# Earlier head preparation in the attention loop, per-tile waits ahead of the first FFN and projection matmuls, and an earlier reload of x

A Trainium2 kernel in raw Bass, reviewed for correctness before it was run.

## The reference

~~~python
import math
import jax, jax.numpy as jnp
from jax import lax
import numpy as np
D_MODEL = 1024
BATCH = 1
SEQ = 128
DEPTH = 1
DEC_BATCH = 1
DEC_SEQ = 1024
PAST_LEN = 128
GRID_W = 64
D_MIX = D_MODEL
N_HEADS_A = 4
HEAD_DIM_A = 64
V_DIM_A = 2 * HEAD_DIM_A
D_ATTN = N_HEADS_A * V_DIM_A
D_RG = D_MIX - D_ATTN
RG_BLOCKS = 8
RG_BLOCK_W = D_RG // RG_BLOCKS
RG_C = 8.0
CONV_W = 4
CONV_PAD_LEFT = 2
D_FF = 2816
N_MOD = 9
D_IN = 3 * D_ATTN + 2 * D_RG
ROPE_BASE = 10000.0
QBLOCK = 128
EPS = 1e-6
kernel_name = 'hymba_diffattn_rglru_macaron_dit_step'
def _rmsnorm(x, g):
    xf = x.astype(jnp.float32)
    y = xf * lax.rsqrt(jnp.mean(xf * xf, axis=-1, keepdims=True) + EPS)
    return (y * g.astype(jnp.float32)).astype(x.dtype)
def _swiglu(h, w_gate, w_up, w_down):
    return (jax.nn.silu(h @ w_gate) * (h @ w_up)) @ w_down
def _rope_2d(x):
    S = x.shape[1]
    rows = S // GRID_W
    row = jnp.repeat(jnp.arange(rows), GRID_W)
    col = jnp.tile(jnp.arange(GRID_W), rows)
    n_freq = HEAD_DIM_A // 4
    inv_freq = ROPE_BASE ** (-jnp.arange(n_freq, dtype=jnp.float32) / n_freq)
    def rot(xh, pos):
        ang = pos.astype(jnp.float32)[:, None] * inv_freq[None, :]
        cos = jnp.cos(ang)[None, :, None, None, :].astype(x.dtype)
        sin = jnp.sin(ang)[None, :, None, None, :].astype(x.dtype)
        x1, x2 = xh[..., :n_freq], xh[..., n_freq:]
        return jnp.concatenate([x1 * cos - x2 * sin, x1 * sin + x2 * cos], axis=-1)
    half = HEAD_DIM_A // 2
    return jnp.concatenate([rot(x[..., :half], row), rot(x[..., half:], col)], axis=-1)
def _diff_attention(q, k, v, lam):
    B, Sq = q.shape[0], q.shape[1]
    nblk = Sq // QBLOCK
    scale = HEAD_DIM_A ** -0.5
    qb = jnp.moveaxis(q.reshape(B, nblk, QBLOCK, N_HEADS_A, 2, HEAD_DIM_A), 1, 0)
    def block(qi):
        s = jnp.einsum('bqhmd,bkhmd->bhmqk', qi, k, preferred_element_type=jnp.float32) * scale
        p = jax.nn.softmax(s, axis=-1)
        pd = p[:, :, 0] - lam * p[:, :, 1]
        return jnp.einsum('bhqk,bkhv->bqhv', pd.astype(v.dtype), v)
    o = lax.map(block, qb)
    return jnp.moveaxis(o, 0, 1).reshape(B, Sq, N_HEADS_A, V_DIM_A)
def _dwconv(x, w, b):
    S = x.shape[1]
    xp = jnp.pad(x, ((0, 0), (CONV_PAD_LEFT, CONV_W - 1 - CONV_PAD_LEFT), (0, 0)))
    return sum(xp[:, j:j + S] * w[j] for j in range(CONV_W)) + b
def _combine(e1, e2):
    a1, b1 = e1
    a2, b2 = e2
    return a1 * a2, a2 * b1 + b2
def _rglru_dir(xc, w_r, b_r, w_i, b_i, lam, h0, reverse):
    B, S, _ = xc.shape
    xf = xc.astype(jnp.float32)
    xblk = xf.reshape(B, S, RG_BLOCKS, RG_BLOCK_W)
    r = jax.nn.sigmoid(jnp.einsum('bsnc,ncd->bsnd', xblk, w_r.astype(jnp.float32)).reshape(B, S, D_RG) + b_r.astype(jnp.float32))
    i = jax.nn.sigmoid(jnp.einsum('bsnc,ncd->bsnd', xblk, w_i.astype(jnp.float32)).reshape(B, S, D_RG) + b_i.astype(jnp.float32))
    log_a = -RG_C * r * jax.nn.softplus(-lam.astype(jnp.float32))
    a = jnp.exp(log_a)
    bx = jnp.sqrt(-jnp.expm1(2.0 * log_a)) * (i * xf)
    h0 = h0.astype(jnp.float32)
    if reverse:
        bx = bx.at[:, -1].add(a[:, -1] * h0)
    else:
        bx = bx.at[:, 0].add(a[:, 0] * h0)
    _, h = lax.associative_scan(_combine, (a, bx), reverse=reverse, axis=1)
    h_last = h[:, 0] if reverse else h[:, -1]
    return h, h_last
def _rglru(xr, xg, p, l, h0):
    xc = _dwconv(xr, p['conv_w'][l], p['conv_b'][l])
    hf, hf_last = _rglru_dir(xc, p['rg_w_r'][l, 0], p['rg_b_r'][l, 0], p['rg_w_i'][l, 0], p['rg_b_i'][l, 0], p['rg_lambda'][l, 0], h0[:, 0], False)
    hb, hb_last = _rglru_dir(xc, p['rg_w_r'][l, 1], p['rg_b_r'][l, 1], p['rg_w_i'][l, 1], p['rg_b_i'][l, 1], p['rg_lambda'][l, 1], h0[:, 1], True)
    y = ((hf + hb) * jax.nn.gelu(xg.astype(jnp.float32))).astype(xr.dtype)
    return y, jnp.stack([hf_last, hb_last], axis=1).astype(xr.dtype)
def _layer(x, c, p, l, ctx):
    B, S, _ = x.shape
    mod = jax.nn.silu(c) @ p['w_mod'][l] + p['b_mod'][l]
    mod = mod.reshape((-1, 1, N_MOD * D_MODEL))
    sh1, sc1, g1, sh2, sc2, g2, sh3, sc3, g3 = jnp.split(mod, N_MOD, axis=-1)
    ng = p['norm_g'][l]
    h = _rmsnorm(x, ng[0]) * (1.0 + sc1) + sh1
    x = x + g1 * 0.5 * _swiglu(h, p['ffn_w_gate'][l, 0], p['ffn_w_up'][l, 0], p['ffn_w_down'][l, 0])
    h = _rmsnorm(x, ng[1]) * (1.0 + sc2) + sh2
    proj = h @ p['w_in'][l]
    q, k, v, xr, xg = jnp.split(proj, [D_ATTN, 2 * D_ATTN, 3 * D_ATTN, 3 * D_ATTN + D_RG], axis=-1)
    q = q.reshape(B, S, N_HEADS_A, 2, HEAD_DIM_A)
    k = k.reshape(B, S, N_HEADS_A, 2, HEAD_DIM_A)
    v = v.reshape(B, S, N_HEADS_A, V_DIM_A)
    lp = p['diff_lambda'][l].astype(jnp.float32)
    lam_init = 0.8 - 0.6 * math.exp(-0.3 * l)
    lam = jnp.exp(jnp.sum(lp[0] * lp[1])) - jnp.exp(jnp.sum(lp[2] * lp[3])) + lam_init
    if ctx is None:
        k_all, v_all = k, v
        h0 = jnp.zeros((B, 2, D_RG), jnp.float32)
    else:
        k_ctx, v_ctx, h0 = ctx
        q = _rope_2d(q)
        k = _rope_2d(k)
        k_all = jnp.concatenate([k, k_ctx.reshape(B, -1, N_HEADS_A, 2, HEAD_DIM_A).astype(k.dtype)], axis=1)
        v_all = jnp.concatenate([v, v_ctx.astype(v.dtype)], axis=1)
    o = _diff_attention(q, k_all, v_all, lam)
    o = _rmsnorm(o, p['subln_g'][l]) * (1.0 - lam_init)
    rg, h_last = _rglru(xr, xg, p, l, h0)
    mix = jnp.concatenate([o.reshape(B, S, D_ATTN), rg], axis=-1) @ p['w_out'][l]
    x = x + g2 * mix
    h = _rmsnorm(x, ng[2]) * (1.0 + sc3) + sh3
    x = x + g3 * 0.5 * _swiglu(h, p['ffn_w_gate'][l, 1], p['ffn_w_up'][l, 1], p['ffn_w_down'][l, 1])
    return x, k.reshape(B, S, N_HEADS_A, 2 * HEAD_DIM_A), v, h_last
def setup_inputs(seed: int = 0) -> dict:
    key = jax.random.key(seed)
    ks = jax.random.split(key, 32)
    f32 = jnp.float32
    nrm = lambda kk, shape, s: jax.random.normal(kk, shape, f32) * s
    a0 = jax.random.uniform(ks[24], (DEPTH, 2, D_RG), f32, 0.9, 0.999)
    return {
        'x_prompt': nrm(ks[0], (BATCH, SEQ, D_MODEL), 1.0),
        'x_sample': nrm(ks[1], (DEC_BATCH, DEC_SEQ, D_MODEL), 1.0),
        'cache_attn_k': nrm(ks[2], (DEC_BATCH, DEPTH, PAST_LEN, N_HEADS_A, 2 * HEAD_DIM_A), 1.0),
        'cache_attn_v': nrm(ks[3], (DEC_BATCH, DEPTH, PAST_LEN, N_HEADS_A, V_DIM_A), 1.0),
        'state_rglru': nrm(ks[4], (DEC_BATCH, DEPTH, 2, D_RG), 0.5),
        'c': nrm(ks[5], (DEC_BATCH, D_MODEL), 1.0),
        'c_ctx': nrm(ks[6], (D_MODEL,), 1.0),
        'norm_g': 1.0 + nrm(ks[7], (DEPTH, 3, D_MODEL), 0.01),
        'w_mod': nrm(ks[8], (DEPTH, D_MODEL, N_MOD * D_MODEL), D_MODEL ** -0.5),
        'b_mod': nrm(ks[9], (DEPTH, N_MOD * D_MODEL), 0.01),
        'ffn_w_gate': nrm(ks[10], (DEPTH, 2, D_MODEL, D_FF), D_MODEL ** -0.5),
        'ffn_w_up': nrm(ks[11], (DEPTH, 2, D_MODEL, D_FF), D_MODEL ** -0.5),
        'ffn_w_down': nrm(ks[12], (DEPTH, 2, D_FF, D_MODEL), D_FF ** -0.5),
        'w_in': nrm(ks[13], (DEPTH, D_MODEL, D_IN), D_MODEL ** -0.5),
        'w_out': nrm(ks[14], (DEPTH, D_MIX, D_MODEL), D_MIX ** -0.5),
        'diff_lambda': nrm(ks[15], (DEPTH, 4, HEAD_DIM_A), 0.1),
        'subln_g': 1.0 + nrm(ks[16], (DEPTH, V_DIM_A), 0.01),
        'conv_w': nrm(ks[17], (DEPTH, CONV_W, D_RG), CONV_W ** -0.5),
        'conv_b': nrm(ks[18], (DEPTH, D_RG), 0.01),
        'rg_w_r': nrm(ks[19], (DEPTH, 2, RG_BLOCKS, RG_BLOCK_W, RG_BLOCK_W), RG_BLOCK_W ** -0.5),
        'rg_b_r': nrm(ks[20], (DEPTH, 2, D_RG), 0.01),
        'rg_w_i': nrm(ks[21], (DEPTH, 2, RG_BLOCKS, RG_BLOCK_W, RG_BLOCK_W), RG_BLOCK_W ** -0.5),
        'rg_b_i': nrm(ks[22], (DEPTH, 2, D_RG), 0.01),
        'rg_lambda': jnp.log(a0) - jnp.log1p(-a0),
        'final_g': 1.0 + nrm(ks[23], (D_MODEL,), 0.01),
    }
def reference(x_prompt, x_sample, cache_attn_k, cache_attn_v, state_rglru, c, c_ctx,
              norm_g, w_mod, b_mod, ffn_w_gate, ffn_w_up, ffn_w_down, w_in, w_out,
              diff_lambda, subln_g, conv_w, conv_b, rg_w_r, rg_b_r, rg_w_i, rg_b_i,
              rg_lambda, final_g):
    p = dict(norm_g=norm_g, w_mod=w_mod, b_mod=b_mod, ffn_w_gate=ffn_w_gate, ffn_w_up=ffn_w_up,
             ffn_w_down=ffn_w_down, w_in=w_in, w_out=w_out, diff_lambda=diff_lambda,
             subln_g=subln_g, conv_w=conv_w, conv_b=conv_b, rg_w_r=rg_w_r, rg_b_r=rg_b_r,
             rg_w_i=rg_w_i, rg_b_i=rg_b_i, rg_lambda=rg_lambda)
    xp = x_prompt
    k_list, v_list, h_list = [], [], []
    for l in range(DEPTH):
        xp, k_l, v_l, h_l = _layer(xp, c_ctx, p, l, None)
        k_list.append(k_l)
        v_list.append(v_l)
        h_list.append(h_l)
    y_prompt = _rmsnorm(xp, final_g)
    new_cache_attn_k = jnp.stack(k_list, axis=1)
    new_cache_attn_v = jnp.stack(v_list, axis=1)
    new_state_rglru = jnp.stack(h_list, axis=1)
    xs = x_sample
    for l in range(DEPTH):
        xs, _, _, _ = _layer(xs, c, p, l, (cache_attn_k[:, l], cache_attn_v[:, l], state_rglru[:, l]))
    y_sample = _rmsnorm(xs, final_g)
    return (y_prompt, y_sample, new_cache_attn_k, new_cache_attn_v, new_state_rglru)
_drawn_inputs = setup_inputs
def setup_inputs(seed=0):
    import zlib
    import numpy as np
    out = dict(_drawn_inputs(seed))
    spreads = {}
    factors = {'cache_attn_k': 36.832,
     'cache_attn_v': 32.208,
     'state_rglru': 13.732,
     'norm_g': 5.923,
     'b_mod': 2.69,
     'subln_g': 200.0,
     'conv_b': 13.313,
     'rg_b_r': 48.387,
     'rg_b_i': 35.796,
     'final_g': 197.181}
    for name, (base, spread) in spreads.items():
        noise = np.random.default_rng([zlib.crc32(name.encode()), seed]).standard_normal(out[name].shape)
        drawn = base * np.exp(spread * noise) if base else spread * noise
        out[name] = __import__('jax').numpy.asarray(drawn.astype(out[name].dtype))
    for name, factor in factors.items():
        out[name] = (out[name] * factor).astype(out[name].dtype)
    return out
~~~

## The kernel before

This version passed the check below.

Parts that the change does not touch are left out, as marked.

~~~python
import math
from contextlib import ExitStack
import numpy as np
import concourse.bass as bass
from concourse import mybir
F32 = mybir.dt.float32
F32R = mybir.dt.float32r
ACT = mybir.ActivationFunctionType
ALU = mybir.AluOpType
AX = mybir.AxisListType
P = 128
D = 1024
KT = D // P
CTX = 128
LAT = 1024
T = CTX + LAT
CH = 384
NC = T // CH
FF = 2816
FT = FF // P
NG = FT // 2
NH = 4
DH = 64
RGT = 4
NB_MOD = 18
PRE = NB_MOD - NG
SLOTS = 5
EPS = 1e-6
KEY_TILES = [1] + [9] * 8
GROUP0 = [0] + [1 + 3 * t for t in range(9)]
GROUPS = GROUP0[9]
MIX_ORDER = (4, 5, 6, 7, 0, 1, 2, 3)
LAM_INIT = 0.8 - 0.6 * math.exp(0.0)
KEYS = T + 128
GRID_W = 64
XC = (0, 7)
# ... lines 37 to 42 left out
def build(nc, a, out):
    ctx = ExitStack()
    with ctx:
        def sem(name):
            return ctx.enter_context(nc.semaphore(name))
        def sb(name, shape, dt=F32, stack=ctx):
            return stack.enter_context(nc.sbuf_tensor("sb_" + name, shape, dt))
# ... lines 50 to 123 left out
        xd = nc.dram_tensor("x_spilled", [KT, P, T], F32, kind="Internal").ap()
        ps = ctx.enter_context(nc.psum_tensor("ps", [P, 8, 512], F32))
# ... lines 126 to 201 left out
        SMALLS = ((cin[:], "c"), (bmod[:], "bmod"), (ng[:], "ng"), (fg[:], "fg"), (convw[:], "convw"),
                  (convb[:], "convb"), (gbias[:], "gbias"), (glam[:, 0], "glam"), (h0[:], "h0"),
                  (subg[:], "subg"), (sel[:], "sel"))
        N_SMALL = 16 * len(SMALLS)
        N_ACST = 16 * 6
        FIRST = {"g0": 3, "u0": 4}
# ... lines 208 to 218 left out
        def stats_bank(z, c):
            return 4 + c if z == 0 else 7
        def first(z, item):
            if z == 0:
# ... lines 223 to 226 left out
        def alone(eng):
            eng.sem_inc(passed[eng is nc.vector], 1)
        @blk.sync
        def _(sp):
            def load_raw(slot, n, src):
                sp.wait_ge(raw_used[slot], n + 1)
                sp.dma_start(raw[:, slot], src).then_inc(raw_full[slot], 16)
            def ffn_loads(z, i, last):
                if z == 0:
                    for q in range(4):
# ... lines 237 to 240 left out
                load_raw(*nth(z, "d1", i), a["w_down"][i * 2 + (z * FT + 1)])
                if not last:
                    load_raw(*nth(z, "g0", i), a["w_gate"][i * 2 + (z * FT + 2)])
                    load_raw(*nth(z, "u0", i), a["w_up"][i * 2 + (z * FT + 2)])
            for dst, name in SMALLS:
                sp.dma_start(dst, a[name]).then_inc(smalls, 16)
            for k in range(KT):
                sp.dma_start(x[:, k], a["x"][k]).then_inc(xin[k], 16)
            for b in range(PRE):
                if b == 4:
                    load_raw(*first(0, "g0"), a["w_gate"][0])
                    load_raw(*first(0, "u0"), a["w_up"][0])
                sp.dma_start(stage[b][:], a["w_mod"][b].rearrange("q p n -> p q n")).then_inc(staged[b], 16)
            with sp.Fori(0, NG - 1) as i:
                ffn_loads(0, i, False)
            ffn_loads(0, NG - 1, True)
            load_raw(0, used_in[0], a["w_in"][0])
            load_raw(1, used_in[1], a["w_in"][1])
            sp.wait_ge(ffn[0]["x"], 3 + NG * NC * KT)
            for k in range(KT):
                sp.dma_start(xd[k], x[:, k]).then_inc(spilled, 16)
            sp.wait_ge(nrm[1]["h"], NC * KT)
            sp.dma_start(gw, a["gw"]).then_inc(gw_in, 16)
            for e in range(2, 8):
                load_raw(e % 2, used_in[e % 2] + e // 2, a["w_in"][e])
# ... lines 266 to 268 left out
            load_raw(1, used_in[1] + 4, a["w_in"][9])
            sp.wait_ge(rg_out, RGT)
            sp.dma_start(out["h"], hout[:]).then_inc(outs, 16)
            for dst, name in ((cosT, "cos"), (sinT, "sin"), (vc, "vc"), (ident, "ident")):
                sp.dma_start(dst[:], a[name]).then_inc(acst, 16)
            sp.dma_start(kc[:], a["kc"].rearrange("h p t -> p h t")).then_inc(acst, 16)
            sp.dma_start(dl[:].rearrange("p a b -> p (a b)"), a["dl"].partition_broadcast(P)).then_inc(acst, 16)
            with sp.Fori(0, 3) as i:
                for f in range(2):
                    load_raw(f, i + (used_in[f] + 5), a["w_in"][i * 2 + (10 + f)])
            sp.wait_ge(v_ev, 18)
            sp.dma_start(out["v"], v[:, 0]).then_inc(outs, 16)
            sp.wait_ge(m_ev, 6 + 16 * NC)
            sp.dma_start(out["k"].rearrange("h p t -> p h t"), x[:, 4:8, 0:CTX]).then_inc(outs, 16)
            load_raw(0, used_wo[0], a["w_out"][0])
            load_raw(1, used_wo[1], a["w_out"][1])
            sp.wait_ge(outs, 48)
            sp.wait_ge(spilled, 16 * KT)
            sp.wait_ge(pp_lo, NH * 5)
            for k in range(KT):
                sp.dma_start(x[:, k], xd[k]).then_inc(xback, 16)
            with sp.Fori(0, 3) as i:
                for f in range(2):
                    load_raw(f, i + (used_wo[f] + 1), a["w_out"][i * 2 + (2 + f)])
            load_raw(*first(1, "g0"), a["w_gate"][FT])
            load_raw(*first(1, "u0"), a["w_up"][FT])
            with sp.Fori(0, NG - 1) as i:
                ffn_loads(1, i, False)
            ffn_loads(1, NG - 1, True)
            for c in range(NC):
                for k in range(KT):
                    sp.wait_ge(y_done, c * KT + k + 1)
                    sp.dma_start(out["y"][k, :, chunk(c)], x[:, k, chunk(c)]).then_inc(y_out, 16)
            sp.wait_ge(y_out, 16 * NC * KT)
        @blk.tensor
        def _(pe):
            for z in range(2):
                pe.sem_inc(ffn[z]["u"], 6)
                pe.sem_inc(ffn[z]["d"], 24)
            def three(o, wH, wL, xH, xL, begin, end):
                pe.matmul(o, wH, xH, start=begin, stop=False)
                pe.matmul(o, wH, xL, start=False, stop=False)
                return pe.matmul(o, wL, xH, start=False, stop=end)
            def stats(z, c, tiles=range(KT)):
                for k in tiles:
                    pe.wait_ge(nrm[z]["sq"], c * KT + k + 1)
                    if k == 0 and c > 0 and z > 0:
                        pe.wait_ge(nrm[z]["sd"], c)
                    pe.matmul(ps[:, stats_bank(z, c), 0:CH], ones[:], tmp[:, k % 2], start=k == 0,
                              stop=k == KT - 1).then_inc(nrm[z]["sq_used"], 1)
            def mod_partial(src, used):
                for kk in range(2):
                    for q in range(4):
                        m = pe.matmul(ps[32 * q:32 * q + 32, 7, :], cs[:, 2 * q + kk, :], src[:, q, kk * 512:(kk + 1) * 512],
                                      start=kk == 0, stop=kk == 1, tile_position=(0, 32 * q))
                        if kk == 1 and q == 3:
                            m.then_inc(mod_prod, 1)
                        elif kk == 1 and used:
                            m.then_inc(raw_used[q], 1)
            def mod_total():
                for n in range(4):
                    m = pe.matmul(ps[:, 7, 2 * n:2 * n + 2], modp[:, n * P:(n + 1) * P], sel[:], start=True, stop=True)
                m.then_inc(mod_sum, 1)
            def mod_block(b):
                if b < PRE:
                    pe.wait_ge(staged[b], 16)
                else:
                    mod_raw_full(b - PRE)
                if b:
                    pe.wait_ge(mod_done, b)
                mod_partial(stage[b] if b < PRE else raw, b >= PRE)
                pe.wait_ge(mod_copy, b + 1)
                mod_total()
# ... lines 342 to 350 left out
            for b in range(4):
                mod_block(b)
            def ffn_pe(z, i, between=None):
                s = ffn[z]
                last = isinstance(i, int) and i == NG - 1
                with_mod = z == 0 and between is None
                if with_mod:
                    mod_raw_full(i)
                    pe.wait_ge(mod_done, i + PRE)
                    mod_partial(raw, True)
                for f in range(2):
                    for c in range(NC):
                        b = (f * NC + c) % 2
                        o = i * 6 + (f * NC + c)
                        if c == 0:
                            for w in "gu":
                                slot, n = nth(z, f"{w}{f}", i)
                                pe.wait_ge(raw_used[slot], n + 2 if f else n)
                        pe.wait_ge(nrm[2 * z]["h"], (c + 1) * KT)
                        pe.wait_ge(s["silu"], o + 1)
                        for k in range(KT):
                            m = three(ps[:, b, 0:CH], guH[f][:, 0, k], guL[f][:, 0, k], hH[:, k, chunk(c)],
                                      hL[:, k, chunk(c)], k == 0, k == KT - 1)
                        m.then_inc(s["g"], 1)
                        pe.wait_ge(s["prod"], o + 1)
                        for k in range(KT):
                            m = three(ps[:, 2 + b, 0:CH], guH[f][:, 1, k], guL[f][:, 1, k], hH[:, k, chunk(c)],
                                      hL[:, k, chunk(c)], k == 0, k == KT - 1)
                        m.then_inc(s["u"], 1)
                        if with_mod and f == 0 and c == 0:
                            pe.wait_ge(mod_copy, i + (PRE + 1))
                            mod_total()
                        if between is not None and f == 0:
                            between(c)
                for w in ("d0", "d1"):
                    slot, n = nth(z, w, i)
                    pe.wait_ge(raw_used[slot], n + 2)
                for c in range(NC):
                    pe.wait_ge(s["hidlo"], i * 6 + (6 + c))
                    for t in range(KT):
# ... lines 391 to 395 left out
                        m.then_inc(s["d"], 1)
                        if last and c == 2:
                            stats(2 * z + 1, 1, (t,))
                    if last and c == 1:
                        if z == 0:
                            pe.wait_ge(mod_done, NB_MOD)
                        stats(2 * z + 1, 0)
            def first_mods(c):
                if c < 2:
                    mod_block(4 + 2 * c)
                    mod_block(5 + 2 * c)
            ffn_pe(0, 0, first_mods)
            with pe.Fori(1, NG - 1) as i:
                ffn_pe(0, i)
            ffn_pe(0, NG - 1)
            def in_chunk(e, c, o, slot_n):
                f = e % 2 if isinstance(e, int) else e[1]
                b = o % 6 if isinstance(o, int) else f * NC + c
                pe.wait_ge(raw_used[f], slot_n + 2)
                pe.wait_ge(nrm[1]["h"], (c + 1) * KT)
                pe.wait_ge(m_ev, o + 1)
                for k in range(KT):
                    m = three(ps[:, b, 0:CH], wiH[:, f, k * P:(k + 1) * P], wiL[:, f, k * P:(k + 1) * P],
                              hH[:, k, chunk(c)], hL[:, k, chunk(c)], k == 0, k == KT - 1)
                m.then_inc(m_ready, 1)
            def gates(j):
                pe.wait_ge(xc_ready, j + 1)
                for n in range(12):
                    c, g = n % NC, n // NC
                    w = slice((j * 4 + g) * DH, (j * 4 + g + 1) * DH)
                    if j * 12 + n >= 2:
                        pe.wait_ge(gate_ev, j * 12 + n - 1)
                    for r in (slice(0, DH), slice(DH, P)):
                        m = pe.matmul(ps[r, 6 + n % 2, 0:CH], gw[r, w], x[r, XC[j % 2], chunk(c)], start=True, stop=True,
                                      tile_position=(r.start, r.start))
                    m.then_inc(gate_ready, 1)
            for c in range(NC):
                for f in range(2):
                    in_chunk(f, c, 2 * c + f, used_in[f])
                if c == 0:
                    stats(1, NC - 1)
# ... lines 437 to 460 left out
            pe.wait_ge(v_ev, 18)
            with pe.Fori(0, 4) as i:
                for f in range(2):
                    for c in range(NC):
                        in_chunk((i, f), c, i * 6 + (24 + f * NC + c), i + (used_in[f] + 4))
            def scores(q, m):
                k0, k1 = (0, CTX) if q == 0 else (CTX, KEYS)
                r = slice(m * DH, (m + 1) * DH)
                for c in range(-(-(k1 - k0) // CH)):
                    w = min(CH, k1 - k0 - c * CH)
                    kk = slice(k0 + c * CH, k0 + c * CH + w)
                    for j, (A, B) in enumerate(((qH, kH), (qH, kL), (qL, kH))):
                        mm = pe.matmul(ps[:, 3 * m + c, 0:w], A[r, q * P:(q + 1) * P], B[r, kk],
                                       start=j == 0, stop=j == 2, tile_position=(m * DH, 0))
                mm.then_inc(s_ready, 1)
            def group(hd, t, g):
# ... lines 477 to 497 left out
            with pe.Fori(0, NH) as hd:
                pe.wait_ge(pp_lo, hd * 5 + 3)
                for n in range(11):
                    for m in range(2):
# ... lines 502 to 507 left out
                    if n == 2:
                        pe.wait_ge(pp_lo, hd * 5 + 5)
                    if n > 1:
                        values(hd, n - 2)
                    if 0 < n < 10:
                        group(hd, n - 1, 2)
            def out_chunk(i, c, between=None):
                for f in range(2):
                    pe.wait_ge(raw_used[f], i + (used_wo[f] + 2))
# ... lines 517 to 524 left out
            for c in range(NC):
                for hd in range(NH):
                    n = c * NH + hd
                    pe.wait_ge(o_nrm, n + 1)
                    if n >= 2:
                        pe.wait_ge(mix_lo, (n - 2) // NH * KT + RGT + (n - 2) % NH + 1)
                    for k in range(3):
                        m = pe.transpose(ps[:, 6 + n % 2, k * P:(k + 1) * P], v[:, c * 3 + k, hd * P:(hd + 1) * P],
# ... lines 533 to 551 left out
        def _(act):
# ... lines 553 to 555 left out
            act.sem_inc(o_ss, 1)
            def cast(dst, slot, n, free=None):
                act.wait_ge(raw_full[slot], n * 16 + 16)
                if free is not None:
                    act.wait_ge(*free)
                act.activation(dst, raw[:, slot], ACT.Copy).then_inc(w_hi, 1)
            def squares(z, c, ready, tiles=range(KT)):
                s = nrm[z]
# ... lines 564 to 575 left out
            def h_hi(z, c, tiles=range(KT)):
                s = nrm[z]
                for k in tiles:
                    act.wait_ge(s["hf"], c * KT + k + 1)
                    for cond, b, e in conds(c):
                        m = act.activation(hH[:, k, b:e], tmp[:, 2 + k % 2, b - c * CH:e - c * CH], ACT.Identity,
                                           bias=mod[:, 3 * z * KT + k, cond:cond + 1])
                    m.then_inc(s["hi"], 1)
            def norm(z, ready):
                squares(z, 0, ready)
# ... lines 586 to 621 left out
            for b in range(6, PRE + 1):
                mod_evac(b, b == PRE)
            def ffn_act(z, i, last, with_mod=True):
                s = ffn[z]
                def hidden(f, c):
# ... lines 627 to 655 left out
            norm(1, lambda c, k: (ffn[0]["x"], 3 + (NG - 1) * 24 + c * KT + k + 1))
            def in_evac(dst, o):
                act.wait_ge(m_ready, o + 1)
                act.activation(dst, ps[:, o % 6, 0:CH], ACT.Copy).then_inc(m_ev, 1)
            for c in range(NC):
                for f in range(2):
# ... lines 662 to 672 left out
            act.wait_ge(spilled, 16 * KT)
            act.wait_ge(nrm[1]["h"], NC * KT)
            for j in range(RGT):
                if j:
# ... lines 677 to 693 left out
                if j < 2:
                    for e in (4 + 2 * j, 5 + 2 * j):
                        for c in range(NC):
                            in_evac(xg[:, e - 4, chunk(c)], e * NC + c)
                            if e % 2 == 0 and c == 1:
                                roots()
                        if e < 6:
                            cast(wiH[:, e % 2], e % 2, e // 2 + 1 + used_in[e % 2])
                        else:
                            cast(wiH[:, e - 6], e - 4, used_in[e - 4])
                else:
                    for t in range(9):
                        v_evac((j - 2) * 9 + t)
                        if t == 3:
                            roots()
                    for kk in range(2):
                        if j == 2:
                            cast(wiH[:, kk], 2 + kk, used_in[2 + kk] + 1)
                        else:
                            cast(wiH[:, kk], kk, used_in[kk] + 4)
            for j in range(RGT):
                act.activation(xg[:, j], xg[:, j], ACT.Gelu_apprx_tanh).then_inc(gelu, 1)
            act.wait_ge(rg_y, RGT)
            def qk_pair(i, last):
                for f in range(2):
                    for c in range(NC):
                        act.wait_ge(m_ready, i * 6 + (24 + f * NC + c + 1))
                        alone(act)
                        act.activation(x[:, i * 2 + f, chunk(c)], ps[:, f * NC + c, 0:CH], ACT.Copy).then_inc(m_ev, 1)
                    if not last:
                        cast(wiH[:, f], f, i + (used_in[f] + 5))
            with act.Fori(0, 3) as i:
                qk_pair(i, False)
            qk_pair(3, True)
            act.wait_ge(m_ev, 6 + 48)
            act.wait_ge(m_ready, 48)
            for e in range(2):
                cast(wiH[:, e], e, used_wo[e])
            act.wait_ge(acst, N_ACST)
            act.wait_ge(lam_p, 1)
            act.activation(lams[:, 2:4], lams[:, 0:2], ACT.Exp).then_inc(lam_e, 1)
            def p_hi(hd, t, g):
                w = min(3, KEY_TILES[t] - 3 * g)
                if w > 0:
                    act.wait_ge(t_ready, hd * GROUPS + (GROUP0[t] + g + 1))
                    act.activation(pTH[:, t % 2, 3 * g:3 * g + w].rearrange("p k n -> p (k n)"), ps[:, 6, 0:w * P],
                                   ACT.Copy).then_inc(t_hi, 1)
            def exps(hd, n, m):
                act.wait_ge(mx_ready, hd * 18 + (2 * n + m + 1))
                if n == 0:
                    src, dst = ps[:, 3 * m, 0:CTX], pr[:, 0, m, 0:CTX]
                else:
                    src = ps[:, 3 * m:3 * m + 3, 0:CH]
                    dst = pr[:, n % 2, m].rearrange("p (c t) -> p c t", c=NC)
                act.activation(dst, src, ACT.Exp, bias=nmx[:, n % 2, m:m + 1],
                               accum_out=sums[:, n % 3, m:m + 1]).then_inc(e_done, 1)
            act.wait_ge(roped, KT)
            with act.Fori(0, NH) as hd:
                act.activation(kH[:, 0:T], x[:, hd + 4], ACT.Copy).then_inc(pp_hi, 1)
                act.activation(kH[:, T:KEYS], kc[:, hd], ACT.Copy).then_inc(pp_hi, 1)
                act.activation(qH[:], x[:, hd], ACT.Copy, scale=DH ** -0.5).then_inc(pp_hi, 1)
                act.activation(vHL[:, 0:9, 0], v[:, :, bass.ds(hd * P, P)], ACT.Copy).then_inc(pp_hi, 1)
                act.activation(vHL[:, 9, 0], vc[:, bass.ds(hd * P, P)], ACT.Copy).then_inc(pp_hi, 1)
                for n in range(12):
                    for m in range(2):
                        if 0 < n < 10:
                            p_hi(hd, n - 1, m)
                        if n < 9:
                            exps(hd, n, m)
                    if 2 <= n < 11:
                        t = n - 2
                        act.wait_ge(o_ready, hd * 9 + (t + 1))
                        act.wait_ge(o_done, hd * 9 + (t + 1))
                        act.activation(tmp[:, t % 2, 0:P], ps[:, 7, 0:P], ACT.Copy,
                                       scale=rec[:, t % 3, 0:1]).then_inc(o_half, 1)
                    if 0 < n < 10:
                        p_hi(hd, n - 1, 2)
                    if n >= 3:
                        t = n - 3
                        act.wait_ge(o_done, hd * 9 + (t + 3))
                        act.wait_ge(o_ss, hd * 9 + (t + 1))
                        alone(act)
                        act.activation(tmp[:, 2, 0:P], v[:, t, bass.ds(hd * P, P)], ACT.Square,
                                       accum_out=ss[:, hd, t:t + 1]).then_inc(o_ss, 1)
            act.wait_ge(o_ss, 1 + NH * 9)
            act.activation(ss[:], ss[:], ACT.Sqrt, bias=eps[:, 0:1], scale=1.0 / P).then_inc(o_sd, 1)
            for c in range(NC):
                for k in MIX_ORDER:
                    if k < NH:
                        n = c * NH + k
                        act.wait_ge(ot_ready, n + 1)
                        act.activation(hH[:, k, chunk(c)], ps[:, 6 + n % 2, 0:CH], ACT.Copy,
                                       scale=subg[:, 0:1]).then_inc(mix_hi, 1)
                    else:
                        act.activation(hH[:, k, chunk(c)], xr[:, k - 4, chunk(c)], ACT.Copy).then_inc(mix_hi, 1)
            with act.Fori(0, 3) as i:
                for f in range(2):
                    cast(wiH[:, f], f, i + (used_wo[f] + 1), (w_ready, i * 6 + (5 + f)))
            act.wait_ge(mix_lo, NC * KT)
            for j, w in enumerate(("g0", "u0")):
                cast(guH[0][:, j].rearrange("p k n -> p (k n)"), *first(1, w))
            norm(2, lambda c, k: (w_x, 6 + 18 + 2 * c + (k - 5 if k > 5 else 0)))
            with act.Fori(0, NG - 1) as i:
                ffn_act(1, i, False)
            ffn_act(1, NG - 1, True)
            norm(3, lambda c, k: (ffn[1]["x"], 3 + (NG - 1) * 24 + c * KT + k + 1))
        @blk.vector
        def _(dve):
            chain = [0]
            def link(ins):
                chain[0] += 1
                ins.then_inc(step, 1)
                dve.wait_ge(step, chain[0])
            def lo(dst, slot, n, hi, count):
                dve.wait_ge(w_hi, count)
                dve.tensor_tensor(dst, raw[:, slot], hi.bitcast(F32), ALU.subtract).then_inc(raw_used[slot], 1)
            def flat(w):
                return w.rearrange("p k n -> p (k n)")
# ... lines 812 to 853 left out
            def gate_of(z):
                s = mod[:, (3 * z + 2) * KT:(3 * z + 3) * KT]
                link(dve.tensor_scalar(s, s, 0.5, None, ALU.mult))
            def apply(z, c, between=None):
                s = nrm[z]
                dve.wait_ge(s["sd"], c + 1)
# ... lines 860 to 862 left out
                def lo_part(k):
                    dve.wait_ge(s["hi"], c * KT + k + 1)
                    for cond, b, e in conds(c):
                        m = dve.scalar_tensor_tensor(hL[:, k, b:e], part(k, b, e), mod[:, 3 * z * KT + k, cond:cond + 1],
# ... lines 867 to 881 left out
                if c == NC - 1:
                    dve.wait_ge(s["h"], NC * KT)
            def final(c, between=None):
                dve.wait_ge(nrm[3]["sd"], c + 1)
                link(dve.reciprocal(rstd[:], rstd[:]))
                for k in range(KT):
# ... lines 888 to 909 left out
            gate_of(0)
            def ffn_dve(z, i, last, w0, with_mod=True):
                s = ffn[z]
                gate = (3 * 2 * z + 2) * KT
                def hidden(f, c):
# ... lines 915 to 921 left out
                    dve.tensor_tensor(hidL[:, f, chunk(c)], tmp[:, 2 + b], hidH[:, f, chunk(c)].bitcast(F32),
                                      ALU.subtract).then_inc(s["hidlo"], 1)
                def weights(dst_lo, dst_hi, item, j):
                    slot, n = nth(z, item, i)
# ... lines 926 to 970 left out
            def conv(j):
                xc = x[:, XC[j % 2]]
                dve.wait_ge(m_ev, 12 if j < 2 else 6 + 3 * (j + 1))
                link(dve.tensor_scalar(xc, xr[:, j], convw[:, j, 2:3], convb[:, j:j + 1], ALU.mult, ALU.add))
                for tap, off in ((0, -2), (1, -1), (3, 1)):
# ... lines 976 to 986 left out
            for j in range(RGT):
# ... lines 988 to 999 left out
                for d in range(2):
# ... lines 1001 to 1003 left out
                    for b, end, init in ((0, CTX, 0.0), (CTX, T, h0[:, j, d:d + 1])):
                        s = slice(b, end) if d == 0 else slice(end - 1, b - 1 if b else None, -1)
                        link(dve.tensor_tensor_scan(x[:, 1 + 2 * d, s], x[:, 5 + d, s], x[:, 2 + 2 * d, s], init,
                                                    ALU.mult, ALU.add))
                    last_t = CTX - 1 if d == 0 else 0
                    link(dve.tensor_copy(hout[:, j, d:d + 1], x[:, 1 + 2 * d, last_t:last_t + 1]))
                dve.tensor_tensor(xr[:, j], x[:, 1], x[:, 3], ALU.add).then_inc(rg_y, 1)
                for kk in range(2):
                    lo(wiL[:, kk], kk if j in (0, 3) else 2 + kk, None, wiH[:, kk], whi_in + 7 + 2 * j + kk)
            for j in range(RGT):
                dve.wait_ge(gelu, j + 1)
# ... lines 1015 to 1022 left out
            for e in range(KT):
                if e < 6:
                    lo(wiL[:, e % 2], e % 2, None, wiH[:, e % 2], whi_in + 15 + e)
                dve.wait_ge(m_ev, 6 + 24 + 3 * (e + 1))
                xt = x[:, e, CTX:T]
                link(dve.stream_shuffle(swp[:], xt, swap))
                link(dve.tensor_tensor(xt, xt, cosT[:], ALU.mult))
                link(dve.tensor_tensor(swp[:], swp[:], sinT[:], ALU.mult))
                link(dve.tensor_tensor(xt, xt, swp[:], ALU.add))
            dve.sem_inc(roped, KT)
            whi_wo = whi_in + 20
            for e in range(2):
                lo(wiL[:, e], e, None, wiH[:, e], whi_wo + e + 1)
            dve.wait_ge(lam_e, 1)
            link(dve.tensor_tensor(nlam[:], lams[:, 3:4], lams[:, 2:3], ALU.subtract))
            link(dve.tensor_scalar(nlam[:], nlam[:], -LAM_INIT, None, ALU.add))
            chain0 = chain[0]
            STEPS = 36
            with dve.Fori(0, NH) as hd:
                k_in = [0]
                def hlink(ins):
                    k_in[0] += 1
                    ins.then_inc(step, 1)
                    dve.wait_ge(step, hd * STEPS + (chain0 + k_in[0]))
                def maxima(n, m):
                    dve.wait_ge(s_ready, hd * 18 + (2 * n + m + 1))
                    src = ps[:, 3 * m, 0:CTX] if n == 0 else ps[:, 3 * m:3 * m + 3, 0:CH]
                    hlink(dve.tensor_reduce(mx[:, n % 2, m:m + 1], src, AX.X if n == 0 else AX.XY, ALU.max))
                    dve.tensor_scalar(nmx[:, n % 2, m:m + 1], mx[:, n % 2, m:m + 1], -1.0, None,
                                      ALU.mult).then_inc(mx_ready, 1)
                def p_lo(t, g):
                    w = min(3, KEY_TILES[t] - 3 * g)
                    if w > 0:
                        dve.wait_ge(t_hi, hd * GROUPS + (GROUP0[t] + g + 1))
                        at_k = slice(3 * g, 3 * g + w)
                        dve.tensor_tensor(flat(pTL[:, t % 2, at_k]), ps[:, 6, 0:w * P],
                                          flat(pTH[:, t % 2, at_k]).bitcast(F32), ALU.subtract).then_inc(t_lo, 1)
                def difference(t):
                    w = CTX if t == 0 else T
                    r = t % 3
                    dve.wait_ge(e_done, hd * 18 + (2 * t + 2))
                    hlink(dve.reciprocal(rec[:, r], sums[:, r]))
                    hlink(dve.scalar_tensor_tensor(coef[:, r:r + 1], sums[:, r, 0:1], nlam[:, 0:1],
                                                   rec[:, r, 1:2], ALU.mult, ALU.mult))
                    dve.scalar_tensor_tensor(pr[:, t % 2, 0, 0:w], pr[:, t % 2, 1, 0:w], coef[:, r:r + 1],
                                             pr[:, t % 2, 0, 0:w], ALU.mult, ALU.add).then_inc(pd_ready, 1)
                at = bass.ds(hd * P, P)
                for j, (dst, src, hi) in enumerate((
                        (kL[:, 0:T], x[:, hd + 4], kH[:, 0:T]), (kL[:, T:KEYS], kc[:, hd], kH[:, T:KEYS]),
                        (qL[:], x[:, hd], qH[:]),
                        (vHL[:, 0:9, 1], v[:, :, at], vHL[:, 0:9, 0]), (vHL[:, 9, 1], vc[:, at], vHL[:, 9, 0]))):
                    dve.wait_ge(pp_hi, hd * 5 + (j + 1))
                    if j == 2:
                        m = dve.scalar_tensor_tensor(dst, src, DH ** -0.5, hi.bitcast(F32), ALU.mult, ALU.subtract)
                    else:
                        m = dve.tensor_tensor(dst, src, hi.bitcast(F32), ALU.subtract)
                    m.then_inc(pp_lo, 1)
                for n in range(11):
                    for m in range(2):
                        if n < 9:
                            maxima(n, m)
                        if 0 < n < 10:
                            p_lo(n - 1, m)
                    if n < 9:
                        difference(n)
                    if n >= 2:
                        t = n - 2
                        dve.wait_ge(o_half, hd * 9 + (t + 1))
                        dve.scalar_tensor_tensor(v[:, t, at], ps[:, 7, P:2 * P], rec[:, t % 3, 0:1], tmp[:, t % 2, 0:P],
                                                 ALU.mult, ALU.add).then_inc(o_done, 1)
                    if 0 < n < 10:
                        p_lo(n - 1, 2)
                assert k_in[0] == STEPS, k_in
            chain[0] += NH * STEPS
            dve.wait_ge(o_sd, 1)
            link(dve.reciprocal(ss[:], ss[:]))
            def sub_norm(c):
                for hd in range(NH):
                    for t in range(3 * c, 3 * c + 3):
                        o = v[:, t, hd * P:(hd + 1) * P]
                        m = dve.tensor_scalar(o, o, ss[:, hd, t:t + 1], None, ALU.mult)
                    m.then_inc(o_nrm, 1)
            sub_norm(0)
            for c in range(NC):
                for j, k in enumerate(MIX_ORDER):
                    dve.wait_ge(mix_hi, c * KT + j + 1)
                    hi = hH[:, k, chunk(c)].bitcast(F32)
                    if k < NH:
                        m = dve.scalar_tensor_tensor(hL[:, k, chunk(c)], ps[:, 6 + (c * NH + k) % 2, 0:CH], subg[:, 0:1], hi,
                                                     ALU.mult, ALU.subtract)
                    else:
                        m = dve.tensor_tensor(hL[:, k, chunk(c)], xr[:, k - 4, chunk(c)], hi, ALU.subtract)
                    m.then_inc(mix_lo, 1)
                    if j == RGT - 1 and c + 1 < NC:
                        sub_norm(c + 1)
            def w_add(i, c, f):
# ... lines 1119 to 1124 left out
            dve.wait_ge(xback, 16 * KT)
            with dve.Fori(0, 3) as i:
                for c in range(NC):
                    for f in range(2):
# ... lines 1129 to 1131 left out
            whi_f2 = whi_wo + 8
            for j, w in enumerate(("g0", "u0")):
                slot, n = first(1, w)
                lo(flat(guL[0][:, j]), slot, n, flat(guH[0][:, j]), whi_f2 + j + 1)
            for c in range(2):
                for f in range(2):
                    w_add(3, c, f)
            apply(2, 0, lambda k: w_add(3, 2, k // 6) if k in (5, 7) else None)
            apply(2, 1)
            apply(2, 2)
            with dve.Fori(0, NG - 1) as i:
                ffn_dve(1, i, False, whi_f2 + 2)
            ffn_dve(1, NG - 1, True, whi_f2 + 2)
    return nc
def program(nc, shapes):
    a = {name: nc.dram_tensor("in_" + name, list(shape), F32, kind="ExternalInput").ap() for name, shape in shapes.items()}
    out = {name: nc.dram_tensor("out_" + name, list(shape), F32, kind="ExternalOutput").ap()
           for name, shape in (("y", (KT, P, T)), ("k", (NH, P, P)), ("v", (P, 512)), ("h", (P, RGT, 2)))}
    return build(nc, a, out)
def rope_tables():
    n = DH // 4
    inv = (np.float32(10000.0) ** (-np.arange(n, dtype=np.float32) / np.float32(n))).astype(np.float32)
    tok = np.arange(LAT)
    pos = np.stack([tok // GRID_W, tok % GRID_W]).astype(np.float32)
    p = np.arange(P)
    ang = pos[(p % DH) // (DH // 2)] * inv[p % n][:, None]
    sign = np.where(p % (2 * n) < n, -1.0, 1.0).astype(np.float32)[:, None]
    return np.cos(ang).astype(np.float32), (np.sin(ang) * sign).astype(np.float32)
def kernel(x_prompt, x_sample, cache_attn_k, cache_attn_v, state_rglru, c, c_ctx, norm_g, w_mod, b_mod,
           ffn_w_gate, ffn_w_up, ffn_w_down, w_in, w_out, diff_lambda, subln_g, conv_w, conv_b,
           rg_w_r, rg_b_r, rg_w_i, rg_b_i, rg_lambda, final_g):
    import concourse.bacc as bacc
    from concourse.bass_utils import run_bass_kernel_spmd
    def cols(w, n):
# ... lines 1166 to 1215 left out
~~~

## The change

The change removes stalls at three phase boundaries. The q/k high-low split for head `hd + 1` moves to step `n == 9` of head `hd` on both the scalar and vector engines, and the v split moves behind the first softmax step, so the tensor engine finds its operands ready when a head begins. The first FFN pair and the first input projection wait for the normalised activations tile by tile instead of a whole chunk at a time. The reload of the spilled `x` starts once the last head's q and k have been split.

~~~diff
--- before.py
+++ after.py
@@ -283,9 +283,9 @@
             load_raw(0, used_wo[0], a["w_out"][0])
             load_raw(1, used_wo[1], a["w_out"][1])
             sp.wait_ge(outs, 48)
             sp.wait_ge(spilled, 16 * KT)
-            sp.wait_ge(pp_lo, NH * 5)
+            sp.wait_ge(pp_lo, (NH - 1) * 5 + 3)
             for k in range(KT):
                 sp.dma_start(x[:, k], xd[k]).then_inc(xback, 16)
             with sp.Fori(0, 3) as i:
                 for f in range(2):
@@ -365,11 +365,14 @@
                         if c == 0:
                             for w in "gu":
                                 slot, n = nth(z, f"{w}{f}", i)
                                 pe.wait_ge(raw_used[slot], n + 2 if f else n)
-                        pe.wait_ge(nrm[2 * z]["h"], (c + 1) * KT)
                         pe.wait_ge(s["silu"], o + 1)
+                        if between is None or f:
+                            pe.wait_ge(nrm[2 * z]["h"], (c + 1) * KT)
                         for k in range(KT):
+                            if between is not None and f == 0:
+                                pe.wait_ge(nrm[2 * z]["h"], c * KT + k + 1)
                             m = three(ps[:, b, 0:CH], guH[f][:, 0, k], guL[f][:, 0, k], hH[:, k, chunk(c)],
                                       hL[:, k, chunk(c)], k == 0, k == KT - 1)
                         m.then_inc(s["g"], 1)
                         pe.wait_ge(s["prod"], o + 1)
@@ -411,11 +414,12 @@
             def in_chunk(e, c, o, slot_n):
                 f = e % 2 if isinstance(e, int) else e[1]
                 b = o % 6 if isinstance(o, int) else f * NC + c
                 pe.wait_ge(raw_used[f], slot_n + 2)
-                pe.wait_ge(nrm[1]["h"], (c + 1) * KT)
                 pe.wait_ge(m_ev, o + 1)
                 for k in range(KT):
+                    if e in (0, 2):
+                        pe.wait_ge(nrm[1]["h"], c * KT + k + 1)
                     m = three(ps[:, b, 0:CH], wiH[:, f, k * P:(k + 1) * P], wiL[:, f, k * P:(k + 1) * P],
                               hH[:, k, chunk(c)], hL[:, k, chunk(c)], k == 0, k == KT - 1)
                 m.then_inc(m_ready, 1)
             def gates(j):
@@ -746,21 +750,26 @@
                     src = ps[:, 3 * m:3 * m + 3, 0:CH]
                     dst = pr[:, n % 2, m].rearrange("p (c t) -> p c t", c=NC)
                 act.activation(dst, src, ACT.Exp, bias=nmx[:, n % 2, m:m + 1],
                                accum_out=sums[:, n % 3, m:m + 1]).then_inc(e_done, 1)
-            act.wait_ge(roped, KT)
-            with act.Fori(0, NH) as hd:
+            def split_qk(hd):
                 act.activation(kH[:, 0:T], x[:, hd + 4], ACT.Copy).then_inc(pp_hi, 1)
                 act.activation(kH[:, T:KEYS], kc[:, hd], ACT.Copy).then_inc(pp_hi, 1)
                 act.activation(qH[:], x[:, hd], ACT.Copy, scale=DH ** -0.5).then_inc(pp_hi, 1)
+            def split_v(hd):
                 act.activation(vHL[:, 0:9, 0], v[:, :, bass.ds(hd * P, P)], ACT.Copy).then_inc(pp_hi, 1)
                 act.activation(vHL[:, 9, 0], vc[:, bass.ds(hd * P, P)], ACT.Copy).then_inc(pp_hi, 1)
+            def head(hd, last):
                 for n in range(12):
                     for m in range(2):
                         if 0 < n < 10:
                             p_hi(hd, n - 1, m)
                         if n < 9:
                             exps(hd, n, m)
+                    if n == 0:
+                        split_v(hd)
+                    if n == 9 and not last:
+                        split_qk(hd + 1)
                     if 2 <= n < 11:
                         t = n - 2
                         act.wait_ge(o_ready, hd * 9 + (t + 1))
                         act.wait_ge(o_done, hd * 9 + (t + 1))
@@ -774,8 +783,13 @@
                         act.wait_ge(o_ss, hd * 9 + (t + 1))
                         alone(act)
                         act.activation(tmp[:, 2, 0:P], v[:, t, bass.ds(hd * P, P)], ACT.Square,
                                        accum_out=ss[:, hd, t:t + 1]).then_inc(o_ss, 1)
+            act.wait_ge(roped, KT)
+            split_qk(0)
+            with act.Fori(0, NH - 1) as hd:
+                head(hd, False)
+            head(NH - 1, True)
             act.wait_ge(o_ss, 1 + NH * 9)
             act.activation(ss[:], ss[:], ACT.Sqrt, bias=eps[:, 0:1], scale=1.0 / P).then_inc(o_sd, 1)
             for c in range(NC):
                 for k in MIX_ORDER:
@@ -1037,9 +1051,19 @@
             link(dve.tensor_tensor(nlam[:], lams[:, 3:4], lams[:, 2:3], ALU.subtract))
             link(dve.tensor_scalar(nlam[:], nlam[:], -LAM_INIT, None, ALU.add))
             chain0 = chain[0]
             STEPS = 36
-            with dve.Fori(0, NH) as hd:
+            def split_qk(hd):
+                for j, (dst, src, hi) in enumerate((
+                        (kL[:, 0:T], x[:, hd + 4], kH[:, 0:T]), (kL[:, T:KEYS], kc[:, hd], kH[:, T:KEYS]),
+                        (qL[:], x[:, hd], qH[:]))):
+                    dve.wait_ge(pp_hi, hd * 5 + (j + 1))
+                    if j == 2:
+                        m = dve.scalar_tensor_tensor(dst, src, DH ** -0.5, hi.bitcast(F32), ALU.mult, ALU.subtract)
+                    else:
+                        m = dve.tensor_tensor(dst, src, hi.bitcast(F32), ALU.subtract)
+                    m.then_inc(pp_lo, 1)
+            def head(hd, last):
                 k_in = [0]
                 def hlink(ins):
                     k_in[0] += 1
                     ins.then_inc(step, 1)
@@ -1066,34 +1090,37 @@
                                                    rec[:, r, 1:2], ALU.mult, ALU.mult))
                     dve.scalar_tensor_tensor(pr[:, t % 2, 0, 0:w], pr[:, t % 2, 1, 0:w], coef[:, r:r + 1],
                                              pr[:, t % 2, 0, 0:w], ALU.mult, ALU.add).then_inc(pd_ready, 1)
                 at = bass.ds(hd * P, P)
-                for j, (dst, src, hi) in enumerate((
-                        (kL[:, 0:T], x[:, hd + 4], kH[:, 0:T]), (kL[:, T:KEYS], kc[:, hd], kH[:, T:KEYS]),
-                        (qL[:], x[:, hd], qH[:]),
-                        (vHL[:, 0:9, 1], v[:, :, at], vHL[:, 0:9, 0]), (vHL[:, 9, 1], vc[:, at], vHL[:, 9, 0]))):
-                    dve.wait_ge(pp_hi, hd * 5 + (j + 1))
-                    if j == 2:
-                        m = dve.scalar_tensor_tensor(dst, src, DH ** -0.5, hi.bitcast(F32), ALU.mult, ALU.subtract)
-                    else:
-                        m = dve.tensor_tensor(dst, src, hi.bitcast(F32), ALU.subtract)
-                    m.then_inc(pp_lo, 1)
+                def split_v():
+                    for j, (dst, src, hi) in enumerate((
+                            (vHL[:, 0:9, 1], v[:, :, at], vHL[:, 0:9, 0]), (vHL[:, 9, 1], vc[:, at], vHL[:, 9, 0]))):
+                        dve.wait_ge(pp_hi, hd * 5 + (j + 4))
+                        dve.tensor_tensor(dst, src, hi.bitcast(F32), ALU.subtract).then_inc(pp_lo, 1)
                 for n in range(11):
                     for m in range(2):
                         if n < 9:
                             maxima(n, m)
                         if 0 < n < 10:
                             p_lo(n - 1, m)
                     if n < 9:
                         difference(n)
+                    if n == 0:
+                        split_v()
+                    if n == 9 and not last:
+                        split_qk(hd + 1)
                     if n >= 2:
                         t = n - 2
                         dve.wait_ge(o_half, hd * 9 + (t + 1))
                         dve.scalar_tensor_tensor(v[:, t, at], ps[:, 7, P:2 * P], rec[:, t % 3, 0:1], tmp[:, t % 2, 0:P],
                                                  ALU.mult, ALU.add).then_inc(o_done, 1)
                     if 0 < n < 10:
                         p_lo(n - 1, 2)
                 assert k_in[0] == STEPS, k_in
+            split_qk(0)
+            with dve.Fori(0, NH - 1) as hd:
+                head(hd, False)
+            head(NH - 1, True)
             chain[0] += NH * STEPS
             dve.wait_ge(o_sd, 1)
             link(dve.reciprocal(ss[:], ss[:]))
             def sub_norm(c):
~~~

## The check

The check is the build for the chip, then a run in the instruction-level simulator with its race detector on. The run must end, and the outputs must be finite and agree with the reference within bounds. The ways it can end:

A. it passes
B. a data race: two accesses to the same memory (SBUF, PSUM or DRAM) that nothing orders, a PSUM bank conflict among them
C. a semaphore race: a wait that different increments can meet, or an increment or clear that is not ordered with a wait and can change what the wait sees
D. deadlock or hang: instructions wait on each other for ever, whether the build finds the cycle, the simulator stops, or the run times out
E. NaN or inf turns up in an output or on the way
F. wrong values: finite, but they differ from the reference by more than the check allows
G. a read of memory that was never written or still holds another tile's data, or an access out of bounds
H. the build refuses the kernel: no space, an operand or instruction that the hardware rules do not allow, or a check of the builder such as low-precision accumulation
I. the chip stops the program with an error

## The review, before the run

**kH, qH, kL, qL rewritten inside the previous head.** This is the riskiest move, because tensor-engine scores read these buffers up to `n = 8`.
- ACT reaches `split_qk(hd + 1)` after `exps(hd, 8, 1)`. That call waited `mx_ready >= hd*18 + 18`, which DVE raises only after `s_ready >= hd*18 + 18`, so every score matmul of the head is finished.
- DVE waited on the same `s_ready` count itself before it writes `kL` and `qL`.
- DVE's reads of the old `kH` came before the `pp_lo` that released those scores.

**Counts.** Both engines produce 3, then 2+3, 2+3, 2+3, then 2.
- `pp_hi` and `pp_lo` therefore pass 3, 5, 8, 10, 13, 15, 18, 20.
- DVE's early split waits `(hd+1)*5 + 1..3`, which is 6, 7, 8 for head 1. `split_v` waits `hd*5 + 4` and `+ 5`.
- PE still waits `hd*5+3` and `hd*5+5`, and both values keep their meaning.
- `hlink` still counts 18 maxima plus 18 in `difference`, which is 36 = `STEPS`. The splits use no link.

**What PE's head-start wait used to imply.** `pp_lo >= hd*5+3` once meant that DVE had finished the previous head. Now it arrives before `p_lo(8, 2)` and the last two output tiles. This place deserves the least trust, since part of the PE loop is not shown.
- Score banks 0–5: DVE's `difference(8)` waited `e_done` up to the head's eighteenth exp before the early split, so the banks are free.
- Bank 6: the first transpose group of the new head needs `pr` from `difference(0)`. DVE runs that after the old `p_lo(8, 2)`.
- Bank 7 and `vHL` reads: `values(hd, 0)` follows `pp_lo >= hd*5+5`, raised by the new head's `split_v`, which comes after all old output tiles.

**vHL and v.** ACT overwrites `vHL` at `n == 0` of the new head. In the old head it waited `o_ready` for `t = 8`, so the old values matmuls are done. The in-place write of `v[:, t, at]` first happens at `n = 2`, after both splits of that head and after `o_half`.

**Small buffers across heads.** `nmx` parity 0 is rewritten after `e_done` for step 8. `pr` parity 0 is rewritten after the new `s_ready`, which is behind PE's old groups. `sums` and `rec` slots were last read at least one step earlier.

**Deadlock.** At `n == 9` ACT needs transpose groups 0 and 1 of tile 8, which need DVE's `p_lo(8, 0)`. That precedes DVE's split. ACT's split has no wait of its own and comes before its `o_half(7)` increment. At `n == 0` DVE's `split_v` waits for ACT work that follows exps already served by `maxima`. No cycle forms.

**Reload of x.** `(NH - 1) * 5 + 3` is 18, raised by the `qL` split of head 3, the last DVE read of `x`. ACT's reads precede it through `pp_hi`. The k output DMA is covered by `outs >= 48`. The reload already ran beside head 3's attention, so starting late in head 2 meets no new live buffer in `x`.

**Per-tile h waits.** DVE raises `h` once per (chunk, tile), and the `hi` wait `c * KT + k + 1` shows tile order.
- FFN: `f == 1` and later trips keep the full-chunk wait. Swapping the order with `silu` is harmless.
- `in_chunk`: `e = 0` runs first for each chunk and waits to `c*8 + 8`, so `e = 1` and later calls inherit it on the in-order PE. A tuple `e` compares false against 0 and 2.
- Banks 0–3 were released by the FFN hidden waits. Banks 4–5 are touched at `h >= 17`, after every residual update that feeds chunk 2's statistics.

**Build.** `hd + 5` is at most 7 and `kc[:, hd + 1]` at most 3 in the three-trip loop. Nested affine expressions such as `n * 16 + 16` already exist. The dynamic ACT copies follow activations, not register waits. Arithmetic is unchanged.

Chances: A 91%, B 4%, C 1%, D 1.5%, E 0.3%, F 0.7%, G 0.5%, H 0.9%, I 0.1%.
Forecast: A

## The result

The version passed the check.

## Which parts matter

Each of these was run through the same check:

- the change without its part at lines 287 to 287 (from `sp.wait_ge(pp_lo, NH * 5)`) of the kernel before: passed the check
- the change without its part at lines 369 to 418 (from `pe.wait_ge(nrm[2 * z]["h"], (c + 1) * KT)`) of the kernel before: passed the check

## Why

The attention part carries the risk, because it refills head operands while the previous head is still finishing.

**kH, qH, kL, qL.** PE reads these through the last score step, `n = 8`.
- ACT reaches `split_qk(hd + 1)` at `n == 9`, after `exps(hd, 8, 1)`. That call waited for `mx_ready` at `hd*18 + 18`.
- DVE raises that count only after `dve.wait_ge(s_ready, hd * 18 + (2 * n + m + 1))` reached the same number. All score matmuls of the head are therefore done before either engine writes.
- Had ACT's split stood before the exps of step 8, `kH` and `qH` could have changed under running scores (not run).

**Counts.** `pp_hi` and `pp_lo` run 3, 5, 8, 10, 13, 15, 18, 20.
- Head 1's early split waits for 6, 7, 8, and head 0's `split_v` waits for 4 and 5.
- PE's `hd * 5 + 3` and `hd * 5 + 5` keep their meaning.
- `if n == 9 and not last` keeps head 3 from asking for `x[:, 8]`, past the `KT` = 8 tiles that the loads of `x` fill.

**PSUM.** `pp_lo >= hd * 5 + 3` can now pass before the old head's tail is done.
- Banks 0–5: the early split follows `difference(8)`, which waited for all 18 `e_done` increments.
- Bank 7 and `vHL`: values begin after `pp_lo >= hd * 5 + 5`. On DVE that follows the old head's last output write. ACT's overwrite of `vHL` follows its `o_ready` wait for `t = 8`.
- Bank 6: new transposes need the `pr` that `difference(0)` finishes, and DVE runs that after the old `p_lo(8, 2)`. The waits inside `group` and `values` are not printed, so this step rests partly on what they must contain.

**Deadlock.** On DVE the first two of the three `p_lo` calls of tile 8 stand before `split_qk(hd + 1)`. ACT's split follows `p_hi(8, 0)` and `p_hi(8, 1)`. If DVE's split stood first, DVE would wait for ACT's `pp_hi`. ACT would wait for a transpose into bank 6, which needs DVE's own `p_lo` to free it: a cycle (not run).

**Reload of x.** The new wait is `(NH - 1) * 5 + 3` = 18.
- The eighteenth increment belongs to head 3's `qL` split, the last read of `x` before the reload. A wait for 17 would let the DMA write `x[:, 3]` during that read (not run).
- The reload can now run beside head 3's `split_v`, which reads `v` and `vc`. Those buffers were live together with all of `x` when head 0 began, so they cannot share bytes with it.

**Per-tile waits.** `c * KT + k + 1` asks for exactly the tile that the next matmuls read. In the FFN, the up matmuls follow on the same in-order engine. In the projection, `e = 0` runs first for each chunk and ends at `(c + 1) * KT`, so `e = 1` inherits it. A tuple `e` matches neither 0 nor 2. Dropping the `+ 1` would let PE read a tile still being written (not run).

**Runs.** The version passed. It also passed without the reload line, and without the per-tile waits. So neither part is needed for the rest to pass the check. The attention part was never removed alone, and no run shows whether any of the three saves time.

## On a chip

The pass shows ordering and values in the simulator; it does not show the speed that the change aims at, and no chip run is shown. The Trainium skill's PSUM page says that two engines on one bank and quadrant at once raise an error on the chip instead of stalling, so the hand-over of banks 6 and 7 between heads would be worth watching there.

## The review in hindsight

The forecast was right. The deciding step was to ask what PE's head-start wait used to imply: "once meant that DVE had finished the previous head". The review then found a replacement order for each bank: `difference(8)` for banks 0–5, `difference(0)` for bank 6 and `split_v` for bank 7. The counts up to 20 and the no-cycle argument at `n == 9` are also borne out by the code.

One argument was thinner than its conclusion. On the reload it says that "The reload already ran beside head 3's attention, so starting late in head 2 meets no new live buffer in `x`". The old wait of 20 also covered head 3's reads of `v` and `vc` in the v split, and the new wait of 18 does not. The old overlap therefore proves nothing about `vc`. The conclusion still holds, because at the start of head 0 every tile of `x` and all of `vc` hold data yet to be read, so they are separate memory.

## What to carry to other kernels

When a producer step moves into the previous trip, a consumer's wait can keep its number and yet lose what it implied about that trip's tail. List every buffer and bank that the old wait covered by implication, and find a new order for each. When a wait is lowered, name the accesses, on every engine, that the old count covered and the new one does not, and check whether any touches the memory being released. When a whole-chunk wait becomes a per-tile wait, check that later readers inherit it through program order on the same engine.
